# A change to a kernel

A Trainium2 kernel in raw Bass. Each change is traced through the code before it is run; then its result is given, and at the end why.

## The inputs

From the reference program:

~~~python
D_MODEL = 1024
BATCH = 1
SEQ = 512
DEPTH = 1
HEAD_DIM = 128
HEADS_PER_GROUP = 4
DILATION_GROUPS = ((128, 1), (512, 4), (2048, 16))
N_GROUPS = 3
ATT_WIDTH = HEADS_PER_GROUP * HEAD_DIM
QKV_WIDTH = N_GROUPS * ATT_WIDTH
BAND_BLOCK = 128
LRU_WIDTH = D_MODEL
LRU_BLOCKS = 16
LRU_BLOCK_DIM = LRU_WIDTH // LRU_BLOCKS
CONV_WIDTH = 4
LRU_C = 8.0
N_BRANCHES = 2
NORM_EPS = 1e-6
NEG_INF = -1e30
SPLIT_SIZES = (QKV_WIDTH, QKV_WIDTH, QKV_WIDTH, ATT_WIDTH, LRU_WIDTH, LRU_WIDTH, N_BRANCHES * D_MODEL)
IN_WIDTH = 3 * QKV_WIDTH + ATT_WIDTH + 2 * LRU_WIDTH + N_BRANCHES * D_MODEL
DEPTH_2 = 2
HEAD_DIM_2 = 64
GM_GROUPS = 4
GM_CHUNK = 128
GM_WIDTH = GM_GROUPS * HEAD_DIM_2
DA_HEADS = 4
DA_QK_DIM = HEAD_DIM_2 // 2
DA_V_DIM = HEAD_DIM_2
DA_QK_WIDTH = DA_HEADS * 2 * DA_QK_DIM
DA_WIDTH = DA_HEADS * DA_V_DIM
NSA_HEADS = 8
NSA_KV_GROUPS = 2
NSA_WIDTH = NSA_HEADS * HEAD_DIM_2
NSA_KV_WIDTH = NSA_KV_GROUPS * HEAD_DIM_2
CMP_LEN = 32
CMP_STRIDE = 16
SLC_LEN = 64
def setup_inputs(seed=0):
    out = dict(first_inputs(seed))
    for name, value in second_inputs(seed + 1).items():
        if name != "x":
            out[name + "_2"] = value
    return out
def setup_inputs(seed=0):
    import zlib
    import numpy as np
    out = dict(_drawn_inputs(seed))
    spreads = {}
    factors = {'b_mod': 4.075,
     'g_pre': 3.17,
     'conv_b': 6.705,
     'b_rg': 64.0,
     'b_ig': 52.069,
     'g_post': 3.913,
     'gm_ln_g_2': 8.0,
     'gm_b_s_2': 2.962,
     'da_lambda_2': 8.0,
     'da_sub_g_2': 6.299,
     'nsa_cmp_pe_2': 48.731}
    for name, (base, spread) in spreads.items():
        noise = np.random.default_rng([zlib.crc32(name.encode()), seed]).standard_normal(out[name].shape)
        drawn = base * np.exp(spread * noise) if base else spread * noise
        out[name] = __import__('jax').numpy.asarray(drawn.astype(out[name].dtype))
    for name, factor in factors.items():
        out[name] = (out[name] * factor).astype(out[name].dtype)
    return out
~~~

## The kernel

This version passes the check below. Parts that the changes do not touch are left out, as marked.

~~~python
import math
import numpy as np
import concourse.bass as bass
from concourse import mybir
F32 = mybir.dt.float32
F32R = mybir.dt.float32r
ALU = mybir.AluOpType
ACT = mybir.ActivationFunctionType
AX = mybir.AxisListType.X
NEG = -1.0e30
BIG = 3.0e38
EPS = 1e-6
# ... lines 13 to 15 left out
FULL, H0, H1 = slice(0, 512), slice(0, 256), slice(256, 512)
# ... lines 17 to 68 left out
    def up(self, key, by=1):
        self.n += by
        self.new[key] = self.n
        return self.sem, by
# ... lines 73 to 76 left out
class Eng(Sig):
# ... lines 78 to 80 left out
    def up(self, key, lets=None):
        if lets is not None:
            self.let[lets] = (self.name, key)
        return super().up(key)
    def wait_ge(self, sig, key):
        v = sig.value(key)
        if v > self.seen.get(sig.name, 0):
            self.e.wait_ge(sig.sem, v)
            self.seen[sig.name] = v
# ... lines 90 to 96 left out
        before, self.held[i], self.at[key] = self.held[i], key, i
# ... lines 98 to 103 left out
def weight_units():
    u = {}
    W = ("w_in", 0)
    def add(name, w, c0, n, k0=0, nk=NK, kind="split"):
        u[name] = ([((w, c0, n, k0, nk), 0, n)], nk, n, kind)
# ... lines 109 to 115 left out
    for jp in range(2):
        for jj in range(2):
            j = jp * 2 + jj
            for g in range(3):
                u["qk", j, g] = ([((W, o + g * 512 + j * 128, 128, 0, NK), 128 * w, 128) for w, o in enumerate((O_Q, O_K))],
# ... lines 121 to 132 left out
    for l in range(2):
        W = ("w_in_2", l)
        for i in range(2):
            st = ("f", l, i)
            wg, wu, wd = (("ffn_" + n, l, i) for n in ("w_gate_2", "w_up_2", "w_down_2"))
            for g, (f0, nf) in enumerate(GROUPS):
# ... lines 139 to 161 left out
            for o, rows in (("o1", O1_ROWS), ("o2", O2_ROWS)):
                for hf in range(2):
                    u[o, l, hf] = ([((("w_out_2", l), hf * 512, 512, r, 1), 0, 512, k) for k, r in enumerate(rows)], 4, 512,
# ... lines 165 to 203 left out
NSA_ITEMS = [(c, b, br) for c in range(4) for b in (3, 0, 2, 1) for br in range(2)]
ALL = (0, 1, 2, 3, 4, 5, 6, 7)
B_DENSE, B_AUX = (0, 1, 2, 3), (4, 5, 6, 7)
# ... lines 207 to 213 left out
def build(nc, A, out, old):
    new = {}
    pe, act, dve, pool, sp = (Eng(nc, e, n, old, new) for e, n in (
# ... lines 217 to 219 left out
    def sig(name):
        return Sig(nc, name, old, new)
# ... lines 222 to 293 left out
    ks, kw = here("ks", 1024), here("kw", 1024)
# ... lines 295 to 327 left out
    index = {n: i for i, n in enumerate(names)}
    split = [i for i, n in enumerate(names) if units[n][3] != "raw"]
# ... lines 330 to 333 left out
    for n_, i in enumerate(i for i in split if i not in extra and i not in place_of):
# ... lines 335 to 339 left out
    raw_in = [sig(f"raw{i}_in") for i in range(2)]
    w_hi, w_lo = sig("w_hi"), sig("w_lo")
    unit_end = new.setdefault("unit_end", {})
    upto = {"sp": 0, "act": 0, "dve": 0}
    def wview(w, c0, n, k0, nk):
# ... lines 345 to 347 left out
        return a.rearrange("(c p) n -> p c n", p=128)[:, k0:k0 + nk, c0:c0 + n]
# ... lines 349 to 360 left out
    def sp_raw(limit):
        while upto["sp"] <= min(limit, len(names) - 1):
            i = upto["sp"]
            parts, nk, n, kind = units[names[i]]
            if i >= 2:
                if i - 2 in place_of:
                    sp.wait_ge(w_lo, (i - 2, halves(i - 2) - 1))
                else:
                    sp.wait_ge(pe, unit_end[names[i - 2], 0])
            for part, o0, w, *at_k in parts:
                k0, k1 = (at_k[0], at_k[0] + part[4]) if at_k else (0, nk)
                nc.sync.dma_start(view(raw[i % 2], nk, n)[:, k0:k1, o0:o0 + w], wview(*part)).then_inc(
                    *raw_in[i % 2].up(i, 16))
            upto["sp"] += 1
# ... lines 375 to 429 left out
    def dense(name, fills, u, m0, src, nk, ready=None, rows=range(NK), cols=FULL, hook=None):
        hi, lo = src
        for j, k in enumerate(rows[:nk]):
            if ready:
                ready(k)
            for i, (key, t) in enumerate(fills):
# ... lines 436 to 443 left out
    def natural(name, key, t, u, tb2, hook=None):
        for i in range(2):
            sl = slice((tb2 * 2 + i) * 128, (tb2 * 2 + i) * 128 + 128)
# ... lines 447 to 464 left out
    ada = [(st, j) + job for st in ("b", ("f", 0, 0), ("f", 0, 1), ("f", 1, 0)) for j, job in enumerate(plan[st])]
    ada_no = {(st, j): n for n, (st, j, *_) in enumerate(ada)}
    ada_end = {st: ada_no[st, len(plan[st]) - 1] if plan[st] else None for st in plan}
    side_in = [sig(f"side{i}_in") for i in range(3)]
# ... lines 469 to 481 left out
    def sp_ada(n):
# ... lines 483 to 485 left out
        if same:
            sp.wait_ge(dve, ("acc", same[-1]))
# ... lines 488 to 623 left out
    ld_res, ld_v = [sig(f"res{i}_in") for i in range(2)], [sig(f"vec{g}_in") for g in range(len(groups))]
    ld_x, ld_mw = [sig(f"x{i}_in") for i in range(4)], [[sig(f"mw{q}{a}_in") for a in range(2)] for q in range(4)]
    ld_wg = sig("gates_in")
# ... lines 627 to 636 left out
    def sp_start():
# ... lines 638 to 648 left out
        sp.wait_ge(pool, "wg0")
# ... lines 650 to 741 left out
    def dve_start():
# ... lines 743 to 776 left out
        for i, u in enumerate(upad):
# ... lines 778 to 854 left out
    def pe_gates_of(c):
        br, bi = bank(("br", c), B_AUX), bank(("bi", c), B_AUX)
        pe.wait_ge(ld_wg, 0)
        pe.wait_ge(dve, ("conv", c))
        nc.tensor.matmul(br[:, :], wrg[:, c * 128:c * 128 + 128], uc[c % 4][:, :], start=True, stop=True).then_inc(
            *pe.up(("br", c)))
# ... lines 861 to 867 left out
    def act_gates_of(p):
# ... lines 869 to 875 left out
        for c in (2 * p, 2 * p + 1):
            act.wait_ge(pe, ("br", c))
            if c >= 4:
                act.wait_ge(dve, ("scan", c - 4))
            nc.scalar.activation(la[c % 4][:, :], ps.of(("br", c))[:, :], use(ACT.Tanh), scale=0.5,
                                 bias=half_b[:, c:c + 1]).then_inc(*act.up(("r", c), lets=("br", c)))
# ... lines 882 to 946 left out
    def pe_recurrent():
        fills = {p: [(("U", c), bank(("U", c), B_DENSE)) for c in (2 * p, 2 * p + 1)] for p in range(2)}
        us = {}
        def part(p, q):
            if p not in us:
                us[p] = unit(("U", p))
            for k in (2 * q, 2 * q + 1):
                pe.wait_ge(dve, ("h", "b1", k))
                for i, (key, t) in enumerate(fills[p]):
# ... lines 956 to 988 left out
        for s, name in enumerate(B_UNITS):
# ... lines 990 to 999 left out
    def pe_b_ada(s, ring):
        for n, when in enumerate(B_WHEN):
            if when + 2 == s:
                pe_ada(n, ring)
    def dve_b_mod(s):
        for n, when in enumerate(B_WHEN):
            if when + 3 == s:
                dve_mod(n)
    def dve_b_ada(s):
        for n, when in enumerate(B_WHEN):
            if when == s:
                dve_ada(n)
    def sp_b_ada(s):
        for n, when in enumerate(B_WHEN):
            if when == s + 1:
                if n == 0:
                    sp.wait_ge(dve, ("a", "b", 7))
                if n == 8:
                    sp.wait_ge(pe, ended(("pb", 3)))
# ... lines 1019 to 1061 left out
    def dve_recurrent():
# ... lines 1063 to 1091 left out
        for s, name in enumerate(B_UNITS):
# ... lines 1093 to 1103 left out
    def sp_recurrent():
        for name in LRU_UNITS[1:]:
            sp_raw(index[name] + 2)
        for s, name in enumerate(B_UNITS):
# ... lines 1108 to 1112 left out
    ld_gm = sig("gm_in")
    ATT_ORDER = [(j, b, n0) for j in range(4) for b, n0, _ in ATT_PARTS]
    ATT_NO = {p: i for i, p in enumerate(ATT_ORDER)}
# ... lines 1116 to 1129 left out
    def pe_att(j):
# ... lines 1131 to 1140 left out
        def values(b, n0, n1):
# ... lines 1142 to 1145 left out
            for i, (g, kb, _) in enumerate(blocks(b)[n0:n1]):
# ... lines 1147 to 1154 left out
        before = None
        for b, n0, n1 in ATT_PARTS:
            t = bank(("at", j, b, n0), A_TR)
            pe.wait_ge(act, ("ae", j, b))
            for i, (_, _, off) in enumerate(blocks(b)[n0:n1]):
# ... lines 1160 to 1250 left out
        before = None
# ... lines 1252 to 1390 left out
    def sp_attention():
        sp.wait_ge(dve, ("acc", 6))
# ... lines 1393 to 1539 left out
    def ffn_units(st):
        n = 0
        for g, (f0, nf) in enumerate(GROUPS):
# ... lines 1543 to 1549 left out
    def pe_ffn(st):
        first = ada_no.get((st, 0), 0)
        for n, name in ffn_units(st):
# ... lines 1553 to 1561 left out
            else:
                _, _, g, q = name
                nf = GROUPS[g][1]
                if g == 2 and q == 2:
                    us = [("d", st, g, q_) for q_ in (2, 2, 3, 3)]
                    us = [(n_, unit(n_)) for n_ in us]
                    pe_tail(st, after(st), [(n_, u, i % 2 * 128) for i, (n_, u) in enumerate(us)], nf, range(nf))
# ... lines 1569 to 1593 left out
                for f in (name[2], name[2] + 1):
                    act.wait_ge(pe, ("g", st, f))
                    if f >= 4:
                        act.wait_ge(dve, ("a", st, f - 4))
                    nc.scalar.activation(tmp[f % 4][:, :], ps.of(("g", st, f))[:, :], use(ACT.Silu)).then_inc(
                        *act.up(("silu", st, f), lets=("g", st, f)))
            elif name[0] == "u":
                for f in (name[2], name[2] + 1):
                    g = min(f // 8, 2)
                    if g:
                        act.wait_ge(pe, ("d", st, g - 1, 7))
                    act_split((st, f), f - GROUPS[g][0], tmp[f % 4][:, :], ("mul", st, f))
            elif name[2] == 2:
                q = name[3]
                if q == 0 and plan[st]:
                    act.wait_ge(pe, ("ada", ada_end[st]))
                if q < 2:
                    for c in (2 * q, 2 * q + 1):
                        act_square(after(st), c, 2, ("x", "d", st, 2, c))
                elif q == 2:
                    act_tail(st, after(st))
    def dve_mu(st, k):
        l = st[1]
        md = mod[1 + l]
        nc.vector.scalar_tensor_tensor(mu, md[:, (k + 1) * 8:(k + 2) * 8], 1.0, V(f"norm_g{l}", k // 3 * 8, 8), ALU.add,
                                       ALU.mult).then_inc(*dve.up(("mu", st)))
        dve.wait_ge(dve, PREV)
    def tail_gain(st):
        return None if st is None else hg if st[0] == "f" else mod[1 + st[1]][:, 40:48]
    def dve_ffn(st):
        _, l, i = st
        md = mod[1 + l]
        k, b4 = 6 * i, before(st)
        add = md[:, k * 8:k * 8 + 8]
        first = ada_no.get((st, 0), 0)
        dve.wait_ge(dve, PREV)
        dve_mu(st, k)
        dve_to_h(st, add, b4, tail_gain(b4))
        nc.vector.tensor_scalar(hg, md[:, (k + 2) * 8:(k + 3) * 8], 0.5, None, ALU.mult).then_inc(*dve.up(("hg_", st)))
        for n, name in ffn_units(st):
            if n == 0:
                if b4 is None:
                    dve_x(1, {})
                dve_modulate(st, 1, mu, add, None, rs2 if b4 is None else rstd)
            if name[2:] != (2, 3):
                dve_w(name)
            if n < len(plan[st]):
                dve_ada(first + n)
            if name[0] == "u":
                for f in (name[2], name[2] + 1):
                    t = tmp[f % 4][:, :]
                    dve.wait_ge(pe, ("u", st, f))
                    dve.wait_ge(act, ("silu", st, f))
                    nc.vector.tensor_tensor(t, t, ps.of(("u", st, f))[:, :], ALU.mult).then_inc(
                        *dve.up(("mul", st, f), lets=("u", st, f)))
                    dve_split((st, f), f - GROUPS[min(f // 8, 2)][0], t)
            elif name[0] == "d":
                _, _, g, q = name
                if g == 2 and q == 2:
                    dve_tail(st, after(st), hg)
                elif (g, q) != (2, 3):
                    for c in (2 * q, 2 * q + 1):
                        dve_xup(st, ("d", st, g, c), c, 2, hg)
                        if g == 2 and c > 1:
                            dve_nacc(after(st), c - 1, 2)
                    if g == 2 and q == 1:
                        dve_nacc(after(st), 3, 2)
            if 0 <= n - 3 < len(plan[st]):
                dve_mod(first + n - 3)
    def sp_ffn(st):
        first, b4 = ada_no.get((st, 0), 0), before(st)
        for n, name in ffn_units(st):
            sp_raw(index[name] + 2)
            for j in ([0, 1] if n == 0 else [n + 1]):
                if j < len(plan[st]):
                    if j == 0:
                        if b4 is None:
                            sp.wait_ge(pe, ("wo", 7, 1))
                        elif b4[0] == "m":
                            sp.wait_ge(pe, ended(("o2", b4[1], 1)))
# ... lines 1674 to 1679 stand in the diff
        return tmp[p % 2 * 2], tmp[p % 2 * 2 + 1]
    def rope_where(l, p):
        if p < 4:
            t = cst["R32"], dat[:, 0:512], dat[:, 512:1024]
        else:
            t = cst["R64"], NC_, NS_
        every = slice(0, 128)
        if p < 2:
            d = [(every, dq[:, p * 512:p * 512 + 512])]
        elif p < 4:
            d = [(every, dk[:, (p - 2) * 512:(p - 2) * 512 + 512])]
# ... lines 1691 to 1699 stand in the diff
        if p >= 2:
            act.wait_ge(dve, ("rd", l, p - 2))
        nc.scalar.activation(pair(p)[0][:, :], ps.of(key)[:, :], ACT.Copy).then_inc(*act.up(("rq", l, p), lets=key))
    def pe_rope(l, p):
        t = bank(("rr", l, p), M_ROPE)
        pe.wait_ge(act, ("rq", l, p))
        nc.tensor.matmul(t[:, :], rope_where(l, p)[0][0], pair(p)[0][:, :], start=True, stop=True).then_inc(
            *pe.up(("rr", l, p)))
    def dve_rope(l, p):
        (_, cos, sin), dsts = rope_where(l, p)
        q0, q1 = pair(p)
        dve.wait_ge(ld_da if p < 4 else ld_l2, l)
        dve.wait_ge(act, ("rq", l, p))
        nc.vector.tensor_tensor(q1[:, :], q0[:, :], cos, ALU.mult).then_inc(*dve.up(("rc", l, p)))
        dve.wait_ge(pe, ("rr", l, p))
        dve.wait_ge(dve, PREV)
        nc.vector.tensor_tensor(q0[:, :], ps.of(("rr", l, p))[:, :], sin, ALU.mult).then_inc(
            *dve.up(("rs", l, p), lets=("rr", l, p)))
        dve.wait_ge(dve, PREV)
        for i, (r, d) in enumerate(dsts):
            nc.vector.tensor_tensor(d, q0[r, :], q1[r, :], ALU.add).then_inc(
                *dve.up(("rd", l, p) if i == len(dsts) - 1 else ("rd", l, p, i)))
    DSC, NSC = 32.0 ** -0.5, 0.125
    def pe_da(l):
        od = [None]
        def step(s):
            if s < 16:
                c, b, par = DA_ITEMS[s]
                w = (b + 1) * 128
                for m in range(2):
                    t = bank(("ds", l, s, m), M_SC)
                    pe.wait_ge(dve, ("rd", l, 3))
                    r = slice((par * 2 + m) * 32, (par * 2 + m) * 32 + 32)
                    nc.tensor.matmul(t[:, 0:w], dq[r, c * 512 + b * 128:c * 512 + b * 128 + 128],
                                     dk[r, c * 512:c * 512 + w], start=True, stop=True).then_inc(*pe.up(("ds", l, s, m)))
            n = s - 5
            if 0 <= n < 16 and n % 2 == 0:
                c, b, _ = DA_ITEMS[n]
                if n % 8 == 0:
                    od[0] = bank(("od", l, c), M_OD)
                for par in range(2):
                    pe.wait_ge(*da_copier(l, n + par))
                pe.wait_ge(act, ("dvn", l, 1))
                pe.wait_ge(dve, ("dvn", l, 0))
                for i in range(b + 1):
                    for par in range(2):
                        hd = c * 2 + par
                        m = nc.tensor.matmul(od[0][par * 64:par * 64 + 64, b * 128:b * 128 + 128],
                                             dvn[:, i * 256 + hd * 64:i * 256 + hd * 64 + 64],
                                             da_P[(n + par) % 4][:, i * 128:i * 128 + 128], start=i == 0, stop=i == b)
                m.then_inc(*pe.up(("dav", l, n + 1)))
            n = s - 3
            if 0 <= n < 16:
                c, b, par = DA_ITEMS[n]
                t = bank(("dt", l, n), M_TR)
                pe.wait_ge(dve, ("dc", l, n))
                for i in range(b + 1):
                    m = turn(t[:, i * 128:i * 128 + 128], E5[2 * n % 7][:, i * 128:i * 128 + 128])
                m.then_inc(*pe.up(("dt", l, n)))
            if s in (12, 20):
                c = s // 20
                t = bank(("db", l, c), M_SC[1:] if c else M_ROPE)
                pe.wait_ge(act, ("dsq", l, c))
                nc.tensor.matmul(t[:, :], cst["bones"], nacc[:, :], start=True, stop=True).then_inc(*pe.up(("db", l, c)))
        for s in range(22):
            step(s)
            yield
    da_P = tmp[4:7] + exs[:1]
    def da_copier(l, n):
        return (act if n % 2 == 0 else dve), ("dp", l, n)
    def da_copy(e, l, n):
        if not 0 <= n < 16 or da_copier(l, n)[0] is not e:
            return
        w = (DA_ITEMS[n][1] + 1) * 128
        e.wait_ge(pe, ("dt", l, n))
        if n >= 4:
            e.wait_ge(pe, ("dav", l, (n - 4) // 2 * 2 + 1))
        src, pt = ps.of(("dt", l, n))[:, 0:w], da_P[n % 4][:, 0:w]
        if e is act:
            nc.scalar.activation(pt, src, ACT.Copy).then_inc(*act.up(("dp", l, n), lets=("dt", l, n)))
# ... lines 1780 to 1906 left out
        t = bank(("ht", l, m), N_TR if m else M_ROPE)
        pe.wait_ge(dve, ("h5", l, m))
        for hc in range(2):
            i = turn(t[:, hc * 64:hc * 64 + 64], gmb[0:64, hc * 128:hc * 128 + 128])
        i.then_inc(*pe.up(("ht", l, m)))
    def act_hidden_turn(l, m):
        act.wait_ge(pe, ("ht", l, m))
        nc.scalar.activation(hid[m][:, :], ps.of(("ht", l, m))[:, 0:128], ACT.Copy).then_inc(
            *act.up(("hid", l, m), lets=("ht", l, m)))
    def pe_kc(l):
        t = bank(("hk", l), M_ROPE)
        pe.wait_ge(ld_w2, l)
        pe.wait_ge(act, ("hid", l, 0))
        for half in range(2):
            for hc in range(2):
                i = nc.tensor.matmul(t[half * 64:half * 64 + 64, 0:64], w2_of(0)[:, hc, :], hid[0][:, hc * 64:hc * 64 + 64],
                                     start=hc == 0, stop=hc == 1)
        i.then_inc(*pe.up(("hk", l)))
    def act_kc(l):
        act.wait_ge(pe, ("hk", l))
        nc.scalar.activation(lamt[:, 0:64], ps.of(("hk", l))[:, 0:64], ACT.Copy).then_inc(*act.up(("ka", l), lets=("hk", l)))
    def pe_kc_turn(l):
        t = bank(("kr", l), M_ROPE)
        pe.wait_ge(act, ("ka", l))
        nc.tensor.matmul(t[:, 0:64], cst["R64"], lamt[:, 0:64], start=True, stop=True).then_inc(*pe.up(("kr", l)))
    def dve_kc(l):
        def g2(a):
            return a.rearrange("p (g c) -> p g c", g=2)
        ka, kb, kc = lamt[:, 0:64], lamt[:, 64:128], lamt[:, 128:192]
        cb, sb2 = (t.unsqueeze(1).to_broadcast((128, 2, 32)) for t in (CC, CS))
        dve.wait_ge(ld_l2, l)
        dve.wait_ge(act, ("ka", l))
        nc.vector.tensor_tensor(g2(kb), g2(ka), cb, ALU.mult).then_inc(*dve.up(("kb", l)))
        dve.wait_ge(pe, ("kr", l))
        nc.vector.tensor_tensor(g2(kc), g2(ps.of(("kr", l))[:, 0:64]), sb2, ALU.mult).then_inc(
            *dve.up(("kcs", l), lets=("kr", l)))
        dve.wait_ge(dve, PREV)
        dve.wait_ge(pool, ("zn", l))
        for par in range(2):
            r = slice(par * 64, par * 64 + 64)
            nc.vector.tensor_tensor(kcz[r, par * 64:par * 64 + 64], lamt[r, 64:128], lamt[r, 128:192], ALU.add).then_inc(
                *dve.up(("kc", l, par)))
    def pe_vc(l):
        t = bank(("hv", l), N_AUX)
        pe.wait_ge(ld_w2, l)
        pe.wait_ge(act, ("hid", l, 1))
        for g in range(2):
            for hc in range(2):
                for q in range(4):
                    i = nc.tensor.matmul(t[q * 32:q * 32 + 32, g * 64:g * 64 + 64],
                                         hid[1][:, hc * 64 + g * 32:hc * 64 + g * 32 + 32], w2_of(1)[:, hc, :],
                                         start=hc == 0, stop=hc == 1)
        i.then_inc(*pe.up(("hv", l)))
    def dve_vc(l):
        at4 = (128, 2, 4, 64)
        dve.wait_ge(pe, ("hv", l))
        nc.vector.tensor_tensor(VB[:, :].rearrange("p (g q d) -> p g q d", g=2, q=4),
                                ps.of(("hv", l))[:, 0:128].rearrange("p (g d) -> p g d", g=2).unsqueeze(2).to_broadcast(at4),
                                cst["quad"].unsqueeze(1).unsqueeze(3).to_broadcast(at4), ALU.mult).then_inc(
                                    *dve.up(("vb", l), lets=("hv", l)))
    def pe_gates(l):
        t = bank(("gt", l), M_ROPE)
        pe.wait_ge(act, ("ng", l))
        for tb in range(4):
            m = turn(t[:, tb * 128:tb * 128 + 128], pair(10)[0][:, tb * 128:tb * 128 + 128])
        m.then_inc(*pe.up(("gt", l)))
    def nsa_E(s, par):
        return (E5[0:6] + exs)[2 * (s % 4) + par]
    def nsa_P(s, par):
        return tmp[3 + 2 * (s % 2) + par]
    EC = E5[6]
    def pe_nsa(l):
        oc = {}
        def compressed(c, start):
            g = c // 2
            pe.wait_ge(dve, ("vb", l))
            pe.wait_ge(act, ("pc", l, 3))
            return nc.tensor.matmul(oc[c][:, :], VB[:, c * 128:c * 128 + 128], pcT[:, g * 512:g * 512 + 512],
                                    start=start, stop=True, skip_group_check=not start)
        def scores(s):
# ... lines 1987 to 1997 stand in the diff
            for par in range(2):
                t = bank(("nt", l, n, par), N_TR)
                pe.wait_ge(dve, ("nn", l, n, par))
                for i in range(b + 1):
                    m = turn(t[:, i * 128:i * 128 + 128], nsa_E(n, par)[:, i * 128:i * 128 + 128])
                m.then_inc(*pe.up(("nt", l, n, par)))
        def values(n):
            c, b, br = NSA_ITEMS[n]
            g = c // 2
            if n % 8 == 0:
                oc[c] = bank(("oc", l, c), N_OC[c % 2:c % 2 + 1])
                if c:
                    compressed(c, True)
                else:
                    nc.tensor.matmul(oc[c][:, :], cst["C"][:, 0:128], cst["C"], start=True, stop=True)
            for par in range(2):
                pe.wait_ge(*nsa_copier(l, n, par))
            pe.wait_ge(dve, ("vsw", l, 0))
            pe.wait_ge(act, ("vsw", l, 1))
            for i in range(b + 1):
                v = vsw[:, i * 256 + br * 128 + g * 64:i * 256 + br * 128 + g * 64 + 64]
                for par in range(2):
                    m = nc.tensor.matmul(oc[c][par * 64:par * 64 + 64, b * 128:b * 128 + 128], v,
                                         nsa_P(n, par)[:, i * 128:i * 128 + 128], start=False, stop=i == b,
                                         skip_group_check=True)
            m.then_inc(*pe.up(("nv", l, n)))
        for s in range(36):
            if s < 32:
                scores(s)
            if 0 <= s - 3 < 32:
                turns(s - 3)
            if 0 <= s - 4:
                values(s - 4)
            if s == 2:
                pe_hidden_turn(l, 1)
            if s in (3, 5, 7, 9):
                b = (s - 3) // 2
                t = bank(("ct", l, b), N_TR)
                pe.wait_ge(dve, ("cn", l, b))
                for g in range(2):
                    m = turn(t[:, g * 128:g * 128 + 128], EC[:, g * 128:g * 128 + 128])
                m.then_inc(*pe.up(("ct", l, b)))
            if s in (1, 3, 5, 7):
                b = s // 2
                t = bank(("cs", l, b), N_AUX)
                pe.wait_ge(dve, ("kc", l, 1))
                for c in range(4):
                    kz = kcz[:, :].rearrange("p (a g c) -> p a g c", a=2, g=2)[:, :, c // 2, :]
                    m = nc.tensor.matmul(t[:, c * 64:c * 64 + 64].rearrange("p (a c) -> p a c", a=2),
                                         nq[:, c * 512 + b * 128:c * 512 + b * 128 + 128], kz, start=True, stop=True)
                m.then_inc(*pe.up(("cs", l, b)))
            if s == 4:
                pe_vc(l)
            if s == 5:
                t = bank(("wt", l), N_TR)
                pe.wait_ge(pool, ("tril", l, 3))
                for g in range(4):
                    m = turn(t[:, g * 128:g * 128 + 128], tmp[2][:, g * 128:g * 128 + 128])
                m.then_inc(*pe.up(("wt", l)))
            if s == 6:
                t = bank(("bs", l), N_TR)
                pe.wait_ge(ld_bs, l)
                for g in range(4):
                    m = nc.tensor.matmul(t[g % 2 * 64:g % 2 * 64 + 64, g // 2 * 128:g // 2 * 128 + 128], ones[0:1, 0:64],
                                         tmp[0][0:1, g * 128:g * 128 + 128], start=True, stop=True)
                m.then_inc(*pe.up(("bs", l)))
            if s == 11:
                compressed(0, False).then_inc(*pe.up(("oc", l, 0)))
            if s in (14, 16):
                c = s // 16
                bo = bank(("bo", l, c), N_OC[0:1])
                pe.wait_ge(act, ("wt", l))
                for tb in range(4):
                    tb2, i = tb // 2, tb % 2
                    pe.wait_ge(dve, ("gm", l, tb2))
                    for g in (2 * c, 2 * c + 1):
                        m = nc.tensor.matmul(bo[g % 2 * 64:g % 2 * 64 + 64, tb * 128:tb * 128 + 128],
                                             tmp[1 + tb2][:, i * 256 + g * 64:i * 256 + g * 64 + 64],
                                             wsT[:, g * 128:g * 128 + 128], start=True, stop=True)
                m.then_inc(*pe.up(("bo", l, c)))
# ... lines 2078 to 2080 left out
    def nsa_copy(e, l, n):
        if not 0 <= n < 32:
            return
        par = 1 if e is act else 0
# ... lines 2085 to 2089 left out
        if e is act:
            act.wait_ge(dve, ("rd", l, 9))
# ... lines 2092 to 2097 left out
    def dve_nsa(l):
        g4 = gates[:, :].rearrange("p (t h r) -> p t h r", t=4, r=3)
        e3 = EC[:, 0:256].rearrange("p (h c) -> p h c", h=8)
        def smallest(s):
            c, b, br = NSA_ITEMS[s]
# ... lines 2103 to 2111 left out
        def norm(n):
            c, b, br = NSA_ITEMS[n]
            w = (b + 1) * 128
            for par in range(2):
                st, q = sts[2 * (n % 8) + par], b * 24 + (2 * c + par) * 3 + 1 + br
# ... lines 2117 to 2203 left out
    def act_nsa(l):
        for s in range(36):
            if s < 32:
                c, b, br = NSA_ITEMS[s]
# ... lines 2208 to 2349 left out
    def act_mixer(l):
# ... lines 2351 to 2388 left out
        act.wait_ge(dve, ("rd", l, 8))
# ... lines 2390 to 2409 left out
        for m in range(2):
# ... lines 2411 to 2413 left out
            act.wait_ge(dve, ("rd", l, 9))
# ... lines 2415 to 2481 left out
        steps(3)
        dve_w(("nq", l, 1), 2, 0)
        steps(1)
        dve_rope(l, 6)
        dve_w(("nq", l, 1), 2)
        steps(1)
        dve_rope(l, 7)
        dve_hidden(l, 0)
        gx1 = dve_gx(l, 1)
        for _ in range(3):
            steps(1)
            next(gx1)
        dve_hidden_silu(l, 0)
        dve_w(("kk", l), 2, 0)
        steps(1)
        for _ in gx1:
            pass
        dve_rope(l, 8)
        dve_w(("kk", l), 2)
        steps(1)
        dve_rope(l, 9)
        steps(2)
        dve_w(("ng", l), 2)
        steps(1)
        dve.wait_ge(act, ("gte", l))
        nc.vector.tensor_scalar(gates[:, :], gates[:, :], 1.0, None, ALU.add).then_inc(*dve.up(("gates1", l)))
        dve.wait_ge(dve, PREV)
        nc.vector.reciprocal(gates[:, :], gates[:, :]).then_inc(*dve.up(("gates", l)))
        steps(2)
        dve_nat("vv", l, vsw)
        dve_w(("vv", l))
        for _ in da:
            pass
        dve_kc(l)
        nsa = dve_nsa(l)
        for name in (("gv", l), ("gu", l)):
            next(nsa)
            dve_w(name, 1, 0)
            next(nsa)
            dve_w(name)
            for _ in range(6):
                next(nsa)
        for c in range(NK):
            for _ in range(2):
                next(nsa)
            if c % 4 < 2:
                dve_w(("o1", l, c // 4), 1, c % 4)
            dve_xup(st, ("o1", l, c), c, 2, gain)
        dve_w(("o2", l, 0))
        for _ in nsa:
            pass
        dve_w(("o2", l, 1))
        nxt = after(st)
        for c in range(4):
            dve_xup(st, ("o2", l, c), c, 2, gain)
            if c > 1:
                dve_nacc(nxt, c - 1, 2)
        dve_nacc(nxt, 3, 2)
        dve_tail(st, nxt, gain)
    def pool_mixer(l):
        b4 = ("f", l, 0)
        if plan[b4]:
            pool.wait_ge(dve, ("acc", ada_end[b4]))
        nc.gpsimd.memset(kcz[:, :], 0.0).then_inc(*pool.up(("zn", l)))
        pool.wait_ge(ld_ws, l)
        w4 = tmp[2][:, :].rearrange("p (g s) -> p g s", g=4)
        for g in range(4):
            nc.gpsimd.tensor_tensor(w4[:, g, :], w4[:, g, :], cst["tril"], ALU.mult).then_inc(*pool.up(("tril", l, g)))
    def sp_mixer(l):
        b4 = ("f", l, 0)
        sp_raw(index["dq", l] + 2)
        sp.wait_ge(pe, ("t", b4, 7, 1))
        nc.sync.dma_start(dat[:, :], A["k_da"]).then_inc(*ld_da.up(l, 16))
        if plan[b4]:
            sp.wait_ge(dve, ("acc", ada_end[b4]))
        nc.sync.dma_start(lamt[:, 0:128], A["da_lambda_2"][l:l + 1].rearrange("o a b -> o (a b)").to_broadcast(
            (128, 128))).then_inc(*ld_lam.up(l, 16))
        nc.sync.dma_start(l2t[:, :], A["k_l2"]).then_inc(*ld_l2.up(l, 16))
        for m in range(2):
            nc.sync.dma_start(w2_of(m), A["nsa_cmp_w2_2"][l, m].rearrange("(c p) n -> p c n", p=128)).then_inc(
# ... lines 2562 to 2567 stand in the diff
        for n in names[index["vv", l]:index["o2", l, 1] + 1]:
            sp_raw(index[n] + 2)
    outs = [sig(f"out{i}") for i in range(8)]
    def pe_end():
        pe_sums("end", 1)
        for tb in range(4):
            for hf in range(2):
                key = ("out", tb, hf)
                t = bank(key, F_DENSE)
                for c in range(4):
                    pe.wait_ge(dve, ("fin", tb // 2, hf * 4 + c))
                    m = turn(t[:, c * 128:c * 128 + 128], x[:, hf * 4 + c, tb * 128:tb * 128 + 128])
                m.then_inc(*pe.up(key))
    def act_end():
        b4 = ("f", 1, 1)
        act_rstd("end", 0, ("nrm", "end", 0), ("nrm", "end", 0))
        for c in TAIL:
            act_square("end", c, 1, ("x", "t", b4, c, 1))
        act_rstd("end", 1, ("nrm", "end", 1), ("nrm", "end", 1))
        for tb in range(4):
            for hf in range(0 if tb < 2 else 1, 2):
                key = ("out", tb, hf)
                act.wait_ge(pe, key)
                nc.scalar.activation(end_slot(2 * tb + hf)[:, :], ps.of(key)[:, :], ACT.Copy).then_inc(
                    *act.up(key, lets=key))
    def end_slot(i):
        return E5[i] if i < 7 else tmp[6]
    def dve_end():
        second = dve_second("end", ("f", 1, 1), hg)
        for hv in range(2):
            cols = COLS[hv]
            dve.wait_ge(dve, PREV)
            dve.wait_ge(act, ("rstd", "end", hv))
            for c in range(NK):
                nc.vector.scalar_tensor_tensor(x[:, c, cols], x[:, c, cols], V("final_g", c, 1), rstd[:, cols], ALU.mult,
                                               ALU.mult).then_inc(*dve.up(("fin", hv, c)))
                if hv == 0:
                    for f in second.get(c, ()):
                        f()
        for tb in (2, 3):
            key = ("out", tb, 0)
            dve.wait_ge(pe, key)
            nc.vector.tensor_copy(end_slot(2 * tb)[:, :], ps.of(key)[:, :]).then_inc(*dve.up(key, lets=key))
    def sp_end():
        for tb in range(4):
            for hf in range(2):
                i = tb * 2 + hf
                sp.wait_ge(act if hf or tb < 2 else dve, ("out", tb, hf))
                nc.sync.dma_start(out[0, tb * 128:tb * 128 + 128, hf * 512:hf * 512 + 512], end_slot(i)[:, :]).then_inc(
                    *outs[i].up(0, 16))
        for o_ in outs:
            sp.wait_ge(o_, 0)
    def pe_program():
        pe_start()
        pe_recurrent()
        pe_attention()
        pe_out()
        for l in range(2):
            pe_ffn(("f", l, 0))
            pe_mixer(l)
            pe_ffn(("f", l, 1))
        pe_end()
    def act_program():
        act_start()
        act_recurrent()
        act_attention()
        act_out()
        for l in range(2):
            act_ffn(("f", l, 0))
            act_mixer(l)
            act_ffn(("f", l, 1))
        act_end()
    def dve_program():
        dve_start()
        dve_recurrent()
        dve_attention()
        dve_out()
        for l in range(2):
            dve_ffn(("f", l, 0))
            dve_mixer(l)
# ... lines 2648 to 2690 left out
~~~

## The check

Each version is built for the chip and then run in the instruction-level simulator with its race detector on. The run must end, and the outputs must be finite and agree with the reference within bounds. A version can fail by a data race, a semaphore race, a deadlock, NaN or inf, wrong values, a read of memory that it has not written, or a refusal by the build. The simulator fills memory that was never written with NaN and refuses most reads of bytes that still belong to an earlier tile. The race detector takes semaphore waits and drains, with what follows from them, as order. Queue order serves between TensorE's matmuls and transposes, except in the row-tile case below; on another engine it does not order a compute instruction's write after an earlier compute instruction's read, whatever the distance. It also counts as data races, when nothing orders them, two engines on one PSUM bank and 32-partition quadrant, reads included; two matmuls from different row tiles of one tiling mode into one bank and quadrant; and two Pool instructions in which different Q7 cores both read or both write the same 16 partitions, the cores being counted from each operand's start partition. A wait on an engine's compute instruction covers its earlier compute instructions. Most reads of SBUF or PSUM bytes last written under another tensor's name are refused, padding included.

## Change 1, to the kernel above

~~~diff
--- before.py
+++ after.py
@@ -1674,6 +1674,7 @@
                     sp_ada(first + j)
     ld_da, ld_l2, ld_lam, ld_w2 = sig("da_in"), sig("l2_in"), sig("lam_in"), sig("w2_in")
     ld_ws, ld_bs = sig("ws_in"), sig("bs_in")
+    cross_in = sig("cross_in")
     PAIR = {("dq", 0): 0, ("dq", 1): 1, ("dk", 0): 2, ("dk", 1): 3, ("n0", 0): 4, ("n0", 1): 5, ("n1", 0): 6,
             ("n1", 1): 7, ("kk", 0): 8, ("kk", 1): 9, ("ng", 0): 10}
     def pair(p):
@@ -1691,9 +1692,7 @@
         elif p < 8:
             d = [(every, nq[:, (p - 4) * 512:(p - 4) * 512 + 512])]
         else:
-            kd = (ks, kw)[p - 8]
-            d = [(slice(g * 64, g * 64 + 64), kd[par * 64:par * 64 + 64, g * 512:g * 512 + 512])
-                 for g in range(2) for par in range(2)]
+            d = [(every, (ks, kw)[p - 8][:, 0:512])]
         return t, d
     def act_rope(l, key, p):
         act.wait_ge(pe, key)
@@ -1987,11 +1986,13 @@
             c, b, br = NSA_ITEMS[s]
             w, g = (b + 1) * 128, c // 2
             pe.wait_ge(dve, ("rd", l, 9))
+            pe.wait_ge(cross_in, (l, br))
             t = [bank(("ns", l, s, par), N_SC) for par in range(2)]
             for par in range(2):
                 r = slice(par * 64, par * 64 + 64)
+                k0 = (g ^ par) * 512
                 nc.tensor.matmul(t[par][:, 0:w], nq[r, c * 512 + b * 128:c * 512 + b * 128 + 128],
-                                 (ks, kw)[br][r, g * 512:g * 512 + w], start=True, stop=True).then_inc(
+                                 (ks, kw)[br][r, k0:k0 + w], start=True, stop=True).then_inc(
                                      *pe.up(("ns", l, s, par)))
         def turns(n):
             b = NSA_ITEMS[n][1]
@@ -2562,6 +2563,11 @@
                 *ld_w2.up(l, 16))
         for n in names[index["dk", l]:index["vv", l]]:
             sp_raw(index[n] + 2)
+        for n, kd in enumerate((ks, kw)):
+            sp.wait_ge(dve, ("rd", l, 8 + n))
+            for par in range(2):
+                r, o = slice(par * 64, par * 64 + 64), slice(64 - par * 64, 128 - par * 64)
+                nc.sync.dma_start(kd[r, 512:1024], kd[o, 0:512]).then_inc(*cross_in.up((l, n), 16))
         sp.wait_ge(dve, ("gates", l))
         nc.sync.dma_start(tmp[2][:, :], A["gm_w_s_2"][l].rearrange("g t s -> t g s")).then_inc(*ld_ws.up(l, 16))
         nc.sync.dma_start(tmp[0][0:1, 0:512], A["gm_b_s_2"][l:l + 1].rearrange("o g t -> o (g t)")).then_inc(*ld_bs.up(l, 16))
~~~

### Trace

1. The hunks, in order.
   - (a) A new semaphore, `cross_in`, made by `sig`.
   - (b) `rope_where` for p = 8 and 9: four destinations in ks/kw become one, `[:, 0:512]`, on all 128 partitions.
   - (c) `scores`: a PE wait on `cross_in` under key (l, br), and column start `k0 = (g ^ par) * 512` for the moving operand.
   - (d) `sp_mixer`: for each of ks and kw, a wait on `("rd", l, 8 + n)`, then two SBUF-to-SBUF DMAs that fill columns 512:1024 from the other partition half's columns 0:512, both counted under key (l, n).
   - No PSUM bank and no tile is added.

2. Hunk (b), operands. `nc.vector.tensor_tensor(d, q0[r, :], q1[r, :], ALU.add)` now has r = 0:128 and d = kd[:, 0:512], all [128, 512]. Both inputs start at partition 0, and so does the output. The loop runs once with i = 0 = len(dsts) - 1, so the key is `("rd", l, p)`. The printed waits name `("rd", l, 8)` and `("rd", l, 9)`, which still exist. The four-part keys `("rd", l, 8, i)` vanish, and no printed line waits on one.

3. Hunks (b) to (d), values. The old loop took rows g*64 of the rope result to every half par at columns g*512, so rows 0:64 carry group 0 and rows 64:128 group 1.
   - After the DVE add, low half at 0:512 = g0 and high half at 0:512 = g1.
   - The DMA for par = 0 has r = 0:64, o = 64:128: low half at 512:1024 = g1.
   - The DMA for par = 1 has r = 64:128, o = 0:64: high half at 512:1024 = g0.
   - Reads: (g, par) = (0,0) takes 0, (1,0) takes 512, (0,1) takes 512, (1,1) takes 0.

   In order: g0, g1, g0, g1. Width w is at most 512, so k0 + w is at most 1024. The selection is right.

4. Do source and destination of one DMA overlap? Columns 0:512 against 512:1024 are disjoint, and each access starts at partition 0 or 64 and steps partitions in dim 0 only. The dtype of ks is set by `here`, whose body is left out. Source and destination share one tensor. The Trainium skill's DMA page allows casts only from GpSimd and counts a float32r destination as a cast, so a float32r ks would matter; no printed line makes it float32r. `lamt`, filled by `nc.sync.dma_start` and used as a matmul operand in `pe_kc_turn`, shows that matmul operands here can be plain. Nothing printed condemns this point.

5. Can SP stall for ever at the new waits? The raw loads for every name before `("vv", l)` are issued first, with two names of lookahead. The DVE reaches rope 8 and 9 after the `kk` steps, then `ng`, then `("gates", l)`. SP already waited for `("gates", l)` at that place, a later DVE event than rd 9. The new waits ask for less, and no cycle forms.

6. Is the old content of columns 512:1024 safely overwritten in l = 1? SP waits for rd(1, 8). That DVE add follows its wait on `("rr", 1, 8)`, a PE instruction issued after the l = 0 scores. PE queue order and waits that cover earlier instructions put the l = 0 reads before it. The overwrite is ordered.

7. Semaphore values. `up` does `self.n += by; self.new[key] = self.n`, and the two DMAs of one n share a key.
   - l = 0, n = 0: 16, then 32, so (0, 0) means 32.
   - l = 0, n = 1: 48, then 64, so (0, 1) means 64.
   - l = 1: (1, 0) means 96 and (1, 1) means 128.

   In `scores`, s = 0 is c = 0, b = 3, br = 0, so PE waits for 32; s = 1 is br = 1, so it waits for 64. Later items find their values seen (`v > self.seen`) and emit nothing. In l = 1 the waits are 96 and 128.

8. Is 32 reached only by the two ks copies? SP issues ks copies D0 and D1 after rd 8, then waits for rd 9 from the DVE, then issues kw copies D2 and D3. That wait says nothing about D0 or D1 having finished, and no line on SP waits on `cross_in`. So all four may be in flight, each adding up to 16 to one semaphore. Parts of all four can bring it to 32 while D0 has not landed. The DMA page of the Trainium skill says exactly this: completion is not FIFO per issuing engine, and two in-flight DMAs on one semaphore can let a wait pass before the earlier has landed.

9. Does something else shield PE's wait for 32? The preceding PE wait is `("rd", l, 9)`, the same event that releases D2 and D3. It makes PE's wait concurrent with all four rather than earlier than the kw pair. No printed instruction that PE waits on has waited for `cross_in`. In layer 1 the base of 64 has been seen by PE at s = 1 of layer 0, and rd(1, 8) follows PE work, so layers do not mix. Within layer 1 the wait for 96 has the same defect against 128.

10. The contrast with neighbours: `ld_w2` also takes two DMAs, but both share one key and its printed waits ask for the full sum of the layer, so the order of completion does not matter. The wait for 64 on `cross_in` is sound in that way; the wait for 32 is not.

11. Consequence for data: at s = 0, par = 1, g = 0, PE reads ks[64:128, 512:1024], written by D1. If D2 or D3 supplied the counts, this read is unordered with D1's write. It follows from the semaphore fault; stale data would need a particular timing, whereas the ambiguous wait stands in every schedule that is traced.

12. Weighing: the index arithmetic, the removed keys and the progress of SP hold. The fault is the intermediate wait at 32 (and 96) on a semaphore that four mutually unordered DMAs increment. The forecast is that the race detector objects to that wait as one that different increments can meet. The remaining doubt is whether the detector treats DMAs of one issuing queue as finishing in order.

Verdict before the run: it fails with a semaphore race (chance of passing: 12 in 100).

### Result

The version failed with a semaphore race.

~~~text
SemaphoreRace: PE (I-6467) waits for semaphore $139 cross_in >= 32, which can be met by SP (I-24554) (incremented it to 16), SP (I-24555) (incremented it to 32) and also by SP (I-24557) (incremented it to 48), SP (I-24558) (incremented it to 64): on hardware the wait may pass after either.
~~~

## Trying a fix

Step 8 found it: `cross_in >= 32` is meant for the ks copies, SP I-24554 and I-24555, but the unordered kw copies, I-24557 and I-24558, raise the same semaphore. Each tensor needs its own semaphore, which also mends the wait for 96 and keeps the copies concurrent.

~~~diff
--- before.py
+++ after.py
@@ -1675,5 +1675,5 @@
     ld_da, ld_l2, ld_lam, ld_w2 = sig("da_in"), sig("l2_in"), sig("lam_in"), sig("w2_in")
     ld_ws, ld_bs = sig("ws_in"), sig("bs_in")
-    cross_in = sig("cross_in")
+    cross_in = [sig(f"cross{i}_in") for i in range(2)]
     PAIR = {("dq", 0): 0, ("dq", 1): 1, ("dk", 0): 2, ("dk", 1): 3, ("n0", 0): 4, ("n0", 1): 5, ("n1", 0): 6,
             ("n1", 1): 7, ("kk", 0): 8, ("kk", 1): 9, ("ng", 0): 10}
@@ -1987,5 +1987,5 @@
             w, g = (b + 1) * 128, c // 2
             pe.wait_ge(dve, ("rd", l, 9))
-            pe.wait_ge(cross_in, (l, br))
+            pe.wait_ge(cross_in[br], l)
             t = [bank(("ns", l, s, par), N_SC) for par in range(2)]
             for par in range(2):
@@ -2568,5 +2568,5 @@
             for par in range(2):
                 r, o = slice(par * 64, par * 64 + 64), slice(64 - par * 64, 128 - par * 64)
-                nc.sync.dma_start(kd[r, 512:1024], kd[o, 0:512]).then_inc(*cross_in.up((l, n), 16))
+                nc.sync.dma_start(kd[r, 512:1024], kd[o, 0:512]).then_inc(*cross_in[n].up(l, 16))
         sp.wait_ge(dve, ("gates", l))
         nc.sync.dma_start(tmp[2][:, :], A["gm_w_s_2"][l].rearrange("g t s -> t g s")).then_inc(*ld_ws.up(l, 16))
~~~

Each semaphore now gets two increments of 16 per layer, and PE waits for the full 32 and then 64. The layer 1 copies follow `("rd", 1, 8)` or `("rd", 1, 9)`, hence PE work after the layer 0 waits, so they cannot serve those waits. One more semaphore is needed. The remaining risk is a hidden second fault, such as an overlap of ks or kw with a tensor in the left-out lines; the index arithmetic itself holds. Chance of passing: 88 in 100.

The patched version passed the check.

The run confirms that `cross_in[0]` and `cross_in[1]` pass the check together with change 1, and that the check finds no second fault behind the first. The patched version was not run on a chip. The patch cures the fault, adds no wait, and gives up only one more semaphore; both pairs of copies may still be in flight together. A semaphore for each tensor is a choice and not the only cure: with one `cross_in`, a wait for the layer's full sum, 64 and then 128, would count all four copies, but the first scores would then also wait for the kw copies. That form was not run.

## Why change 1 failed

The deciding rule is in the DMA page of the Trainium skill: the semaphore of a DMA counts engines that finish independently, so with two transfers in flight on one semaphore, a wait for less than their full sum can pass before the transfer that it is meant for has landed. Before the change the DVE wrote all of ks and kw itself, and the PE wait on `("rd", l, 9)` covered those writes.

The fault can show on a chip: that page reports stale reads on trn2 from such sharing. This kernel on a chip: not run.

The trace in hindsight. Step 8 decided the case, and steps 7 and 10 hold: the totals of 16, 32, 48 and 64 match the message, and both DMAs of `ld_w2` carry one key.

The result settles step 12's doubt for this wait: here the detector does not take the increments that DMAs from one issuing queue make to one semaphore as landing in order. The patched version's pass, with the same copies, also shows that step 4's dtype question, which rested on the left-out body of `here`, is no obstacle to the check. The layer 1 half of the fault, 96 against 128, is not named in the message; it follows from the same arithmetic.

To carry over. When DMAs share one semaphore, find for each wait the increments that it does not count. Each of them must be ordered after the wait, or after the increments that the wait counts; otherwise the value does not say which transfer landed.
